# Transformer layer: two attention branches with rotary embedding, RMS norms and MLP

A Trainium2 kernel in Tile, and a series of changes to it. Each change is traced through the code, then its result is given.

The kernel runs one layer over 256 tokens: two attention branches of eight heads each, an output projection, and an MLP, with RMS norms. Large matmuls split each operand into a high and a low F32R part and sum three products in PSUM, while `Weights` loads, splits and keeps several weight tiles ahead of TensorE. Work that accompanies a projection is written as generators, and `Flow` advances them by an estimated TensorE clock, which fixes the order in which the code emits instructions under `tc.manual_schedule()`. In the first branch `evac_a` scales the q, k and v accumulators, rotates q and k, and brings them into transposed form through a DRAM round trip and 32-by-32 VectorE transposes; `heads_a` then computes scores, softmax and the product with v. Tile supplies the semaphores and gives each tile its slot at its first write, once the slot's earlier tile is released.

## The inputs

The reference program's inputs, by name, type and shape:

~~~text
x: float32 [1, 256, 2048]
positions: int32 [1, 256]
norm_attn_pre: float32 [1, 2048]
norm_attn_post: float32 [1, 2048]
w_in: float32 [1, 2048, 4160]
q_latent_norm: float32 [1, 512]
kv_latent_norm: float32 [1, 512]
w_uq: float32 [1, 512, 1536]
w_ukv: float32 [1, 512, 2048]
w_out: float32 [1, 2048, 2048]
norm_mlp_pre: float32 [1, 2048]
norm_mlp_post: float32 [1, 2048]
w_up: float32 [1, 2048, 8192]
w_down: float32 [1, 8192, 2048]
~~~

## The kernel

This version passes the check below. Parts that the changes do not touch are left out, as marked.

~~~python
import numpy as np
import concourse.bass as bass
import concourse.tile as tile
from concourse import mybir
from concourse.masks import make_identity
F32 = mybir.dt.float32
F32R = mybir.dt.float32r
I32 = mybir.dt.int32
BF16 = mybir.dt.bfloat16
AF = mybir.ActivationFunctionType
OP = mybir.AluOpType
PSUM = bass.MemoryType.PSUM
P = 128
D = 2048
S = 256
NB = S // P
KD = D // P
HA = 8
HB = 8
NOPE = 128
RB = 64
RA = 32
QR = 512
KVR = 512
FF = 4 * D
EPS = 1e-6
THETA = 500000.0
CONFIGS = ((128, 1), (512, 4), (2048, 16))
NEG = -1e30
SCALE_A = 128.0 ** -0.5
SCALE_B = float((NOPE + RB)) ** -0.5
CW = 1024
MAGIC = 1.5 * 2.0 ** 23
PI_LO = 3.1415925
# ... lines 35 to 37 left out
def shape_constants(order):
    fa = (THETA ** (-np.arange(0, RA, 2, dtype=np.float64) / RA)).astype(np.float32)
    fb = (THETA ** (-np.arange(0, RB, 2, dtype=np.float64) / RB)).astype(np.float32)
    freq = np.concatenate([-fa, fa, -fb, fb, fa, fa, fb, fb])
# ... lines 42 to 52 left out
RAW_BUFS, W_BUFS, W_AHEAD, AHEAD_NORM = 5, 8, 6, 4
APART = (5, 7)
FINE = 6
X_PIECES = ((2, 1, 1), (3, 2, 2), (5, 4, 3), (8, 7, 3), (11, 10, 3), (14, 13, 3))
N_WARM = 8
B_ORDER = ("k0", "k1", "q0", "k2", "q1", "k3", "q2", "q3")
OUT_PIECES = ((0, 0, 512), (1, 0, 512), (2, 0, 512), (3, 0, 256), (3, 256, 256))
DA = (3.0, 0.5, 3.0, 3.0, 4.0, 3.0, 0.5)
DB = (2.5, 0.5, 2.0, 3.0, 3.0, 2.0)
D_PAIR, D_KR = 3.5, 10.0
D_LOADED, D_LATENT = (13.0, 9.0), 3.5
D_X0, D_X, D_SS, D_TAB = 8.0, 3.0, 3.0, (14.0, 20.0)
D_NORM, D_HT, D_SECOND = 4.5, 1.5, 4.0
UP_STEP = 2.4
D_BACK, D_TURN, D_NEG, D_LO, D_ADD = 12.0, 8.0, 9.0, 2.0, 26.0
SUMS_AHEAD = 2
UP_PAIRS = [(), *[("ab", "ab2", "ab"), ("ab2", "ab", "ab2")] * 2, ("ab", "ab2", "ab"), ("ab2", "ab", "raw"),
            ("ab", "raw", "raw")]
def up_steps(first, *groups):
    steps = [("k", k) for k in first]
    for i, ks in enumerate(groups):
        steps += [("w", i)] + [("k", k) for k in ks]
    return steps
THREE = up_steps(range(6, 11), (11, 12), (13,), (14, 15))
UP_STEPS = [up_steps(range(16))] + [THREE] * 7
ST = 10 * 256
N_SEVEN = [sum(w == "w" for w, _ in steps) for steps in UP_STEPS]
DOWN_SEVEN = ((7, 9, 11, 13, 15, 19, 21, 23, 27, 29), range(3, 28, 2))
AWAY = range(3, 12, 2)
LATE = 10
SHARED = [k for k in DOWN_SEVEN[0] if k in DOWN_SEVEN[1]]
GT = FF // 512
DOWN_STEPS = [[s for kp in range(2 * GT)
               for s in ([("w", kp)] if kp in ws else [("k", 2 * kp), ("k", 2 * kp + 1)])] for ws in DOWN_SEVEN]
MM = 512 / 2400 + 0.0025
TR = 0.109
class Flow:
    def __init__(self):
        self.clock = 0.0
        self.chains = []
    def start(self, gen, delay=0.0):
        c = [self.clock + delay, gen]
        self.chains.append(c)
        return c
    def spend(self, us):
        self.clock += us
    def pump(self):
        while self.chains:
            c = min(self.chains, key=lambda c: c[0])
            if c[0] > self.clock:
                return
            self._step(c)
    def _step(self, c):
        try:
            c[0] = self.clock + next(c[1])
        except StopIteration:
            self.chains.remove(c)
    def until(self, reached):
        while not reached():
            c = min(self.chains, key=lambda c: c[0])
            self.clock = max(self.clock, c[0])
            self._step(c)
    def finish(self, *chains):
        self.until(lambda: not any(c in self.chains for c in chains))
class Weights:
    def __init__(self, nc, pool, split, bufs, ahead):
        self.nc, self.pool, self.split_fn = nc, pool, split
        self.bufs, self.limit, self.ahead = bufs, bufs, ahead
        self.specs, self.tiles, self.done = [], [], []
        self.first, self.after = {}, {}
    def plan(self, *spec):
        self.specs.append(spec)
        self.done.append(False)
        return len(self.specs) - 1
    def load(self, src, w, name):
        raw = self.pool.tile([P, CW], F32, tag="raw", bufs=RAW_BUFS, name=name)
        out = raw[:, :w]
        if len(src.shape) == 3:
            out = out.rearrange("p (k n) -> p k n", k=src.shape[1])
        self.nc.sync.dma_start(out=out, in_=src)
        return raw
    def emit(self, upto):
        upto = min(upto, self.done.index(False) + self.limit, len(self.specs))
        while len(self.tiles) < upto:
            i = len(self.tiles)
            spec = self.specs[i]
            make = len(spec) == 1
            for f in self.first.pop(i, ()):
                f()
            if not make:
                src, nk, n, g = (*spec, None)[:4]
                w = nk * n
# ... lines 145 to 147 left out
            hi = self.pool.tile([P, CW], F32R, tag="hi", bufs=self.bufs, name=f"hi{i}")
            lo = self.pool.tile([P, CW], F32R, tag="lo", bufs=self.bufs, name=f"lo{i}")
# ... lines 150 to 153 left out
            def v(t):
                return t[:, :w].rearrange("p (k n) -> p k n", k=nk)
# ... lines 156 to 159 left out
    def get(self, i):
        self.emit(i + 1 + self.ahead)
        return self.tiles[i]
    def free(self, i):
        self.done[i] = True
class Chunk:
    def __init__(self, weights, src, c0, n, kpts, cuts=None, plan=True):
        self.n, self.cuts = n, cuts or [(0, n)]
        self.weights, self.src, self.c0, self.kpts = weights, src, c0, kpts
        self.tiles = []
        self.nk = sum(kpts)
        if plan:
            self.plan(len(kpts))
    def plan(self, n):
        for kp in self.kpts[len(self.tiles):len(self.tiles) + n]:
            k = sum(self.kpts[:len(self.tiles)])
            src = self.src[k * P:(k + kp) * P, self.c0:self.c0 + self.n]
            self.tiles.append((self.weights.plan(src, kp, self.n), k, kp))
# ... lines 178 to 188 left out
def layer(nc, tc, io):
    flow = Flow()
    def pool(name, side, **kw):
        return tc.alloc_tile_pool(name=name, bufs=1, side=side, **kw)
    con = pool("con", "left")
    spare_con = con.tile([P, 32], F32, name="spare_con")
    wp = pool("wp", "left")
    ps = tc.alloc_tile_pool(name="ps", bufs=1, space=PSUM)
    dram = tc.alloc_tile_pool(name="dram", bufs=1, space=bass.MemoryType.DRAM)
    turn = {}
    def bank(i, name):
        return ps.tile([P, 512], F32, tag=f"bank{i}", bufs=1, name=name)
    def next_bank(first, n, name):
        k = turn[first] = turn.get(first, -1) + 1
        return bank(first + k % n, name)
    def acc_bank(name):
        return next_bank(0, 4, name)
    def tp_bank(name):
        return next_bank(4, 2, name)
    def at_bank(name):
        return next_bank(6, 2, name)
    def mm(out, a, b, start, stop, cost=MM):
        nc.tensor.matmul(out, a, b, start=start, stop=stop)
        flow.spend(cost)
    def transpose(out, a):
        nc.tensor.transpose(out, a, ident)
        flow.spend(TR)
    def split(hi, lo, src, g=None):
        if g is not None:
            return split_gain(hi, lo, src, g)
        nc.scalar.activation(hi, src, AF.Copy)
        nc.vector.tensor_tensor(out=lo, in0=src, in1=hi.bitcast(F32), op=OP.subtract)
    def split_gain(hi, lo, src, g):
        nc.scalar.activation(hi, src, AF.Copy, scale=g)
        nc.vector.scalar_tensor_tensor(
            out=lo, in0=src, scalar=g, in1=hi.bitcast(F32), op0=OP.mult, op1=OP.subtract)
    def tok(t, k, b):
        return t[:, k, b * P:(b + 1) * P]
    weights = Weights(nc, wp, split, W_BUFS, W_AHEAD)
    gcol = con.tile([P, 8 + KD], F32, name="gcol")
# ... lines 229 to 248 left out
    def up_weight(j, k):
        return io["w_up"][k * P:(k + 1) * P, j * CW:(j + 1) * CW]
# ... lines 251 to 253 left out
        def fetch():
            ab = st["ab"] = load()
            st["a"], st["b"] = [ab[:, :CW], ab[:, CW:]] if not isinstance(ab, list) else ab
# ... lines 257 to 267 left out
        def b11(hi, lo):
            split(hi[:, :H], lo[:, :H], st["a"][:, :H])
        return (fetch, sums), [b11] + [lambda hi, lo, n=n: split(hi, lo, st[n]) for n in "but"]
    def load_two(raw, queue, src):
        queue.dma_start(out=raw.rearrange("p (k n) -> p k n", k=2), in_=src.rearrange("(k p) n -> p k n", p=P))
        return raw
    def seven_up(j, kp):
        def load():
            if UP_PAIRS[j][kp] == "raw":
                return [weights.load(up_weight(j, 2 * kp + i), CW, f"raw_w{j}_{kp}{i}") for i in range(2)]
            return load_two(late[UP_PAIRS[j][kp]], nc.gpsimd if (j, kp) > (1, 0) else nc.sync,
                            io["w_up"][2 * kp * P:(2 * kp + 2) * P, j * CW:(j + 1) * CW])
        return seven(load, lambda: [late["up"].tile([P, CW], F32, tag="T", bufs=2, name=f"{n}{j}_{kp}") for n in "tu"])
    def down_sums(c, kp):
        q = late["st"][:, 2 * CW:2 * CW + 512]
        k = 2 * (kp % 2)
        four_sums(q, uT[kp // 2][:, k:k + 2, :].rearrange("p k s -> p (k s)"))
        left[c, kp] = q
    def down_parts(c, kp):
        st = dpl["dp"].tile([P, CW], F32R, tag="s", bufs=2, name=f"s{c}_{kp}")
        return st, [[st[:, w * 512 + i * P:w * 512 + (i + 1) * P] for w in range(2)] for i in range(4)]
    def down_split(c, kp):
        q = left[c, kp]
        st, left[c, kp] = down_parts(c, kp)
        split(st[:, :512], st[:, 512:], q)
        skeep[kp] = st
    def down_back(c, kp):
        st, left[c, kp] = down_parts(c, kp)
        nc.gpsimd.dma_start(out=st.bitcast(F32), in_=skeep[kp])
    def plan_seven(fetch_sums, fs, after, more=(), late_sums=0, last=()):
        at = max(len(weights.specs) - SUMS_AHEAD, after)
        fetch, sums = fetch_sums
        for n, f in (*more, (0, fetch), (-late_sums, sums), *((0, f) for f in last)):
            weights.first.setdefault(at - n, []).append(f)
        return [weights.plan(f) for f in fs], len(weights.specs)
    wide_u, after = [], 0
    for j in range(FF // CW):
        wide_u.append([])
        for what, k in UP_STEPS[j]:
            if what == "k":
                ts = [weights.plan(up_weight(j, k), 1, CW, *([gcol[:, 8 + k:9 + k]] if j < 2 or k >= 2 * max(N_SEVEN) else []))]
            else:
                ts, after = plan_seven(*seven_up(j, k), after, (), SUMS_AHEAD + 1 if not k and N_SEVEN[j - 1] else 0)
            wide_u[j].append((what, k, ts))
    def down_weight(c, k):
        return io["w_down"][k * P:(k + 1) * P, c * CW:(c + 1) * CW]
    def seven_down(c, kp):
        def load():
            n = DOWN_SEVEN[c].index(kp)
            raw = dpl["ab"]
            if n % 2:
                raw = late["u01" if c else "c"]
            return load_two(raw, nc.gpsimd if c or n > 1 else nc.sync, io["w_down"][2 * kp * P:(2 * kp + 2) * P, c * CW:(c + 1) * CW])
        return seven(load, lambda: [late["st"][:, i * CW:(i + 1) * CW] for i in range(2)])
    dpl, left, skeep, wide_d = {}, {}, {}, []
    for c in range(2):
        wide_d.append([])
        for what, k in DOWN_STEPS[c]:
            if what == "k":
                ts = [weights.plan(down_weight(c, k), 1, CW)]
            else:
                q, parts_q, back = [lambda c=c, k=k, f=f: f(c, k) for f in (down_sums, down_split, down_back)]
                more = {"last": (back,)} if c and k in SHARED else {"more": ((2, q), (1, parts_q))}
                ts, after = plan_seven(*seven_down(c, k), after, **more)
            wide_d[c].append((what, k, ts))
    def in_order(n, apart=(0, 0)):
        f, l = apart[0], n - apart[1]
        return ([(t, b) for b in range(NB) for t in range(f)] + [(t, b) for t in range(f, l) for b in range(NB)]
                + [(t, b) for b in range(NB) for t in range(l, n)])
    def proj(aT, chs, name, order=None, need=None, bank_of=None):
        accs = [[[(bank_of or acc_bank)(f"acc_{name}_{c}_{b}_{i}") for i in range(len(ch.cuts))] for b in range(NB)]
                for c, ch in enumerate(chs)]
        order = order or [(0, t, b) for t, b in in_order(len(chs[0].tiles))]
        left = {(c, b): len(ch.tiles) for c, ch in enumerate(chs) for b in range(NB)}
        uses = {}
        for c, t, b in order:
            ch = chs[c]
            i, k0, kp = ch.tiles[t]
            ws = [weights.get(x) for x in (i if isinstance(i, list) else [i])]
            i = i if isinstance(i, list) else [i]
            if need:
                need(k0 + kp - 1, b)
            if i[0] < FINE:
                hl = [(0, 0), (1, 0)], [(0, 1)]
            else:
                hl = [(0, 0), (0, 1), (1, 0)],
            for g, passes in enumerate(hl):
                for kk in range(kp):
                    k = k0 + kk
                    for j, (o, m) in enumerate(ch.cuts):
                        wt, o = (ws[j], 0) if len(ws) > 1 else (ws[0], o)
                        for p, (x, w) in enumerate(passes):
                            mm(accs[c][b][j][:, :m], tok(aT[x], k, b), wt[w][:, kk, o:o + m],
                               k == 0 and g == 0 and p == 0,
                               k == ch.nk - 1 and g == len(hl) - 1 and p == len(passes) - 1, MM * m / 512)
                    flow.pump()
            left[c, b] -= 1
            for x in i:
                uses[x] = uses.get(x, 0) + 1
                if uses[x] == NB:
                    weights.free(x)
            if not left[c, b]:
                yield c, b, accs[c][b]
    def rstd_of(ss, n, width, name, by=None):
        t = con.tile([P, n], F32, tag="rs_t", bufs=2, name=f"t_{name}")
        r = con.tile([P, n], F32, name=f"rstd_{name}")
        s, e = by or (1.0 / width, EPS)
        nc.vector.tensor_scalar(t, ss, s, e, op0=OP.mult, op1=OP.add)
        nc.gpsimd.tensor_tensor(out=r, in0=t, in1=neg_half.to_broadcast([P, n]), op=OP.pow)
        return r
    mix = pool("mix", "right")
    pa = pool("pa", "right")
    early = pool("early", "left")
    mixT = [mix.tile([P, HA + HB, S], F32R, name=f"mixT_{w}") for w in ("hi", "lo")]
    mix.tile([P, 64], F32, name="mix_pad")
    xT = [pa.tile([P, KD, S], F32R, name=f"xT_{w}") for w in ("hi", "lo")]
    pa.tile([P, 104], F32, name="pa_pad")
    neg_half = con.tile([P, 1], F32, name="neg_half")
    nc.gpsimd.memset(neg_half, -0.5)
    ident = con.tile([P, P], F32, name="ident")
    make_identity(nc, ident)
    warm = con.tile([P, 1], F32, name="warm")
    if N_WARM:
        zero = mix.tile([P, 512], BF16, name="zero")
        nc.vector.memset(zero, 0.0)
        wb = tp_bank("warm")
        for _ in range(N_WARM):
            nc.tensor.matmul(wb, zero[:, :P], zero, start=True, stop=True)
    def x_load(k0, nk):
        raw = wp.tile([P, CW], F32, tag="raw", bufs=RAW_BUFS, name=f"xraw{k0}")
        v = raw[:, :nk * (S + 1)].rearrange("p (k s) -> p k s", k=nk)
        nc.sync.dma_start(out=v, in_=io["xt"][k0 * P:(k0 + nk) * P, :].rearrange("(k p) s -> p k s", p=P))
        return v
    def x_piece(k0, nk):
        v = x_load(k0, nk)
        for kk in range(nk):
            k = k0 + kk
            split_gain(xT[0][:, k, :], xT[1][:, k, :], v[:, kk, :S], v[:, kk, S:S + 1])
    for i, k0, nk in X_PIECES:
        weights.first[i] = [lambda k0=k0, nk=nk: x_piece(k0, nk)]
    nc.scalar.activation(warm, neg_half, AF.Copy)
    x0 = x_load(0, 1)[:, 0]
    def x_first():
        nc.vector.tensor_scalar_mul(xT[0][:, 0, :], x0[:, :S], x0[:, S:])
        nc.vector.scalar_tensor_tensor(out=xT[1][:, 0, :], in0=x0[:, :S], scalar=x0[:, S:],
                                       in1=xT[0][:, 0, :].bitcast(F32), op0=OP.mult, op1=OP.subtract)
    weights.after[0] = [x_first]
    weights.emit(2)
    xs = [mix.tile([P, D], F32, name=f"x{b}") for b in range(NB)]
    cst = mix.tile([P, 704], F32, name="cst")
    freq, bias_a, bias_b = cst[:, 0:192], cst[:, 192:448], cst[:, 448:704]
    pos_i = con.tile([P, NB], I32, name="pos_i")
    trig = mix.tile([P, 2, NB, 96], F32, name="trig")
    ss0 = con.tile([P, NB], F32, name="ss0")
    ss0h = con.tile([P, NB, 2], F32, name="ss0h")
    rstd0 = []
    def prelude():
        yield D_X0
        nc.scalar.dma_start(out=gcol, in_=io["gains"])
        for pc in range(4):
            for b in range(NB):
                c = slice(pc * 512, (pc + 1) * 512)
                nc.sync.dma_start(out=xs[b][:, c], in_=io["x"][b * P:(b + 1) * P, c])
                yield D_X
        yield D_SS
        for b in range(NB):
            for pc in range(2):
                c = slice(pc * 1024, (pc + 1) * 1024)
                junk = pa.tile([P, 1024], BF16, tag="v", name=f"junk0_{b}{pc}")
                nc.scalar.activation(junk, xs[b][:, c], AF.Square, accum_out=ss0h[:, b, pc:pc + 1])
                yield 1.5
        nc.vector.reduce_sum(ss0, ss0h, axis=mybir.AxisListType.X)
        rstd0.append(rstd_of(ss0, NB, D, "pre"))
    def tables():
        yield D_TAB[0]
        nc.scalar.dma_start(out=pos_i, in_=io["pos"])
        nc.scalar.dma_start(out=cst, in_=io["consts"])
        yield D_TAB[1]
        pos_f = con.tile([P, NB], F32, name="pos_f")
        nc.vector.tensor_copy(pos_f, pos_i)
        ang = pa.tile([P, 2, NB, 96], F32, tag="s", bufs=2, name="ang")
        kk_ = pa.tile([P, 2, NB, 96], F32, tag="s", bufs=2, name="kk_")
        for w in range(2):
            for b in range(NB):
                nc.vector.tensor_scalar_mul(ang[:, w, b, :], freq[:, w * 96:(w + 1) * 96], pos_f[:, b:b + 1])
            nc.vector.tensor_scalar(kk_[:, w], ang[:, w], 1.0 / (2 * np.pi), 0.25 * w, op0=OP.mult, op1=OP.add)
        yield 1.0
        nc.vector.tensor_scalar(kk_, kk_, MAGIC, -MAGIC, op0=OP.add, op1=OP.add)
        for c in (C1, C2, C3):
            nc.vector.scalar_tensor_tensor(out=ang, in0=kk_, scalar=-c, in1=ang, op0=OP.mult, op1=OP.add)
        yield 1.0
        nc.vector.tensor_scalar_add(ang[:, 1], ang[:, 1], float(np.pi / 2))
        nc.vector.tensor_scalar(ang, ang, PI_LO, -PI_LO, op0=OP.min, op1=OP.max)
        yield 4.0
        nc.scalar.activation(trig, ang, AF.Sin)
    def rope(tmp_pool, dst, src, half, nh, first, name):
        w = 2 * half
        def table(i, lo, hi):
            return trig[:, i, :, first + lo:first + hi].unsqueeze(2).to_broadcast([P, NB, nh, hi - lo])
        t1 = tmp_pool.tile([P, NB, nh, w], F32, tag="rp1", bufs=1, name=f"rp1_{name}")
        t2 = tmp_pool.tile([P, NB, nh, w], F32, tag="rp2", bufs=1, name=f"rp2_{name}")
        nc.vector.tensor_tensor(out=t1, in0=src, in1=table(1, 0, w), op=OP.mult)
        nc.vector.tensor_tensor(out=t2[:, :, :, :half], in0=src[:, :, :, half:], in1=table(0, 0, half), op=OP.mult)
        nc.vector.tensor_tensor(out=t2[:, :, :, half:], in0=src[:, :, :, :half], in1=table(0, half, w), op=OP.mult)
        nc.vector.tensor_tensor(out=dst, in0=t1, in1=t2, op=OP.add)
    def softmax_pv(wk, dl, sc, bias, scale, v, head, name):
        s = wk.tile([P, 384], F32, tag="s", bufs=2, name=f"s_{name}")
        st = wk.tile([P, 8], F32, tag="st", bufs=3, name=f"st_{name}")
        spans = ((0, 128, bias[:, 128:256]), (128, 384, bias))
        for i, (a, e, m) in enumerate(spans):
            nc.vector.tensor_tensor_reduce(
                out=s[:, a:e], in0=sc[:, a:e], in1=m, op0=OP.add, op1=OP.max, scale=1.0,
                scalar=-3e38, accum_out=st[:, i:i + 1])
        nc.vector.tensor_scalar_mul(st[:, 2:4], st[:, 0:2], -scale)
        yield dl[2]
        for i, (a, e, m) in enumerate(spans):
            nc.scalar.activation(s[:, a:e], s[:, a:e], AF.Exp, bias=st[:, 2 + i:3 + i], scale=scale,
                                 accum_out=st[:, 4 + i:5 + i])
        yield dl[3]
        nc.vector.reciprocal(st[:, 6:8], st[:, 4:6])
        for i, (a, e, m) in enumerate(spans):
            nc.vector.tensor_scalar_mul(s[:, a:e], s[:, a:e], st[:, 6 + i:7 + i])
        yield dl[4]
        tp = tp_bank(f"pT_{name}")
        for c in range(3):
            transpose(tp[:, c * P:(c + 1) * P], s[:, c * P:(c + 1) * P])
        pT = wk.tile([P, 384], F32, tag="pT", bufs=2, name=f"pT_{name}")
        nc.scalar.activation(pT, tp[:, :384], AF.Copy)
        yield dl[5]
        o = at_bank(f"o_{name}")
        mm(o[:, :S], v[0], pT[:, :S], True, False, 2 * MM)
        mm(o[:, P:S], v[1], pT[:, S:384], False, True, MM)
        split(mixT[0][:, head, :], mixT[1][:, head, :], o[:, :S])
    def heads_a(qkv, half, hs, after, delay):
        while any(c in flow.chains for c in after):
            yield 0.5
        yield delay
        for h in hs:
            nm = f"a{half}{h}"
            qT, kT = [qkv[w][:, :2, h * P:(h + 1) * P] for w in "qk"]
            sc = at_bank(f"sc_{nm}")
            mm(sc[:, 0:128], qT[:, 0], kT[:, 0], True, True, MM)
            mm(sc[:, 128:384], qT[:, 1], kT, True, True, 2 * MM)
            yield DA[1]
            yield from softmax_pv(pa, DA, sc, bias_a, SCALE_A,
                                  [qkv["v"][:, b, h * 128:(h + 1) * 128] for b in range(NB)], half * 4 + h, nm)
            yield DA[6]
    def evac_a(t, accs, nm, half):
        while pre in flow.chains:
            yield 0.5
        for b in range(NB):
            out, a = t[:, b + (nm != "v"), :], accs[b][0]
            if nm != "v":
                out, a = [v.rearrange(f"p ({o}) -> p a h c", a=4, h=4) for v, o in ((out, "a h c"), (a, "h a c"))]
            nc.scalar.activation(out, a, AF.Copy, scale=rstd0[0][:, b:b + 1])
        yield 1.0
        while tab in flow.chains:
            yield 0.5
        if nm == "v":
            return
        tv = t[:, 1:, :128].rearrange("p b (h d) -> p b h d", d=RA)
        rope(pa, tv, tv, RA // 2, 4, 0, f"{nm}{half}")
        keeps = [dram.tile([P, 512], F32, name=f"keep{nm}{half}{b}") for b in range(NB)]
        yield 2.0
        for b in range(NB):
            nc.gpsimd.dma_start(out=keeps[b].rearrange("(a t) (q c) -> (t q) a c", a=4, q=4),
                                in_=t[:, b + 1, :].rearrange("m (a c) -> m a c", a=4))
        yield 5.0
        for b in range(NB):
            nc.gpsimd.dma_start(out=t[:, b + 1, :], in_=keeps[b])
        yield D_LOADED[half]
        for b in range(NB):
            nc.vector.transpose(t[:, b, :].rearrange("p (h t q) -> p h q t", h=4, q=4),
                                t[:, b + 1, :].rearrange("p (q h c) -> p h q c", q=4, h=4))
            yield 1.0
    pre = flow.start(prelude())
    tab = flow.start(tables())
    heads, evacs = [], []
    for half in range(2):
        qkv = {}
        for nms in (("qk", "v") if not half else "qkv"):
            accs = [acc for _, _, acc in proj(xT, [ch_a[half, nms]], f"{nms}{half}",
                                              bank_of=at_bank if (half, nms) == (0, "v") else None)]
            for i, nm in enumerate(nms):
                if half and nm == "v":
                    flow.finish(*heads)
                if not half and nm != "v":
                    t = early.tile([P, NB + 1, 512], F32, name=f"{nm}_{half}")
                else:
                    t = pa.tile([P, NB + (nm != "v"), 512], F32, tag=nm, name=f"{nm}_{half}")
                qkv[nm] = t
                evacs.append(flow.start(evac_a(t, [[acc[i]] for acc in accs], nm, half)))
            flow.pump()
        flow.finish(*heads)
        heads = [flow.start(heads_a(qkv, half, hs, evacs, d), 2.0) for hs, d in (((0, 1), 2.5), ((2, 3), 2.5 + D_PAIR))]
    early.release()
    lat = pool("lat", "left")
    ckv = lat.tile([P, NB, KVR + RB], F32, name="ckv")
    cq = lat.tile([P, NB, QR], F32, name="cq")
    ss1 = con.tile([P, 2, NB], F32, name="ss1")
    rstd1 = {}
    latT = {"kv": [t[:, HA + 4:, :] for t in mixT]}
    def latent(c, i, n, pl):
        for b in range(NB):
            junk = pl.tile([P, 512], BF16, tag="junk", bufs=1, name=f"junk_{n}{b}")
            nc.scalar.activation(junk, c[:, b, :512], AF.Square, accum_out=ss1[:, i, b:b + 1])
        rstd1[n] = rstd_of(ss1[:, i, :], NB, 512, n)
        cT = latT[n]
        for k2 in range(2):
            t = tp_bank(f"c{n}t_{k2}")
            for kk in range(2):
                k = 2 * k2 + kk
                for b in range(NB):
                    transpose(t[:, kk * S + b * P:kk * S + (b + 1) * P], c[:, b, k * P:(k + 1) * P])
            for kk in range(2):
                k = 2 * k2 + kk
                g = (4 if n == "kv" else 0) + k
                split_gain(cT[0][:, k, :], cT[1][:, k, :], t[:, kk * S:(kk + 1) * S], gcol[:, g:g + 1])
            yield 1.0
    for _, b, acc in proj(xT, [ch_ckv], "ckv"):
        for i in range(2):
            nc.scalar.activation(ckv[:, b, i * 288:(i + 1) * 288], acc[i][:, :288], AF.Copy, scale=rstd0[0][:, b:b + 1])
    kv_chain = flow.start(latent(ckv, 0, "kv", lat), D_LATENT)
    for _, b, acc in proj(xT, [ch_cq], "cq"):
        nc.scalar.activation(cq[:, b, :], acc[0], AF.Copy, scale=rstd0[0][:, b:b + 1])
    flow.finish(kv_chain, *heads)
    pa.release()
    pb = pool("pb", "right")
    krT = pb.tile([P, 2, S], F32, name="krT")
    def shared_key():
        kr = pb.tile([P, NB, 2, RB], F32, name="kr")
        for j in range(2):
            rope(pb, kr[:, :, j:j + 1, :], ckv[:, :, 512:576].unsqueeze(2), RB // 2, 1, 32, f"kr{j}")
        nc.gpsimd.memset(krT, 0.0)
        yield 3.0
        t = tp_bank("krt")
        for b in range(NB):
            transpose(t[:, b * P:(b + 1) * P], kr[:, b].rearrange("p a d -> p (a d)"))
        for j in range(2):
            nc.vector.tensor_copy(krT[j * 64:(j + 1) * 64, j, :], t[j * 64:(j + 1) * 64, :S])
    latT["q"] = [pb.tile([P, 4, S], F32R, name=f"cqT_{w}") for w in ("hi", "lo")]
    pb.tile([P, 104], F32, name="pb_pad")
    q_chain = flow.start(latent(cq, 1, "q", pb), 2.0)
    kr_chain = flow.start(shared_key(), D_KR)
    kT = pb.tile([P, HB, S], F32, name="kT")
    vB = pb.tile([P, NB, HB, 128], F32, name="vB")
    def keys(pr, kb):
        t = tp_bank(f"kt{pr}")
        for h in range(2):
            for b in range(NB):
                transpose(t[:, h * S + b * P:h * S + (b + 1) * P], kb[:, b, h, :])
        nc.vector.tensor_copy(kT[:, 2 * pr:2 * pr + 2, :], t.rearrange("p (h s) -> p h s", h=2))
        yield 0
    def pair_b(pr, qb, after):
        qv = qb.rearrange("p b (h d) -> p b h d", d=192)
        qr = pb.tile([P, NB, 2, RB], F32, tag="qr", bufs=1, name=f"qr{pr}")
        rope(pb, qr, qv[:, :, :, 128:192], RB // 2, 2, 32, f"qr{pr}")
        yield 1.0
        t = tp_bank(f"qt{pr}")
        for h in range(2):
            for b in range(NB):
                transpose(t[:, h * S + b * P:h * S + (b + 1) * P], qv[:, b, h, :128])
        qT = pb.tile([P, 2, S], F32, tag="qT", bufs=2, name=f"qT{pr}")
        nc.vector.tensor_copy(qT, t.rearrange("p (h s) -> p h s", h=2))
        yield 1.5
        t = tp_bank(f"qrt{pr}")
        for b in range(NB):
            transpose(t[:, b * P:(b + 1) * P], qr[:, b].rearrange("p a d -> p (a d)"))
        qrT = pb.tile([P, S], F32, tag="qrT", bufs=2, name=f"qrT{pr}")
        nc.vector.tensor_copy(qrT, t[:, :S])
        yield DB[0]
        for c in after:
            while c in flow.chains:
                yield 0.5
        def head(j):
            h = 2 * pr + j
            sc = at_bank(f"sc_b{h}")
            for o, b in ((0, 0), (128, 1)):
                n = (b + 1) * P
                qs = slice(b * P, (b + 1) * P)
                mm(sc[:, o:o + n], qT[:, j, qs], kT[:, h, :n], True, False, (b + 1) * MM)
                mm(sc[:, o:o + n], qrT[:, qs], krT[:, j, :n], False, True, (b + 1) * MM)
            yield DB[1]
            yield from softmax_pv(pb, DB, sc, bias_b, SCALE_B, [vB[:, b, h, :] for b in range(NB)], HA + h, f"b{h}")
        second = flow.start(head(1), D_PAIR)
        yield from head(0)
        while second in flow.chains:
            yield 0.5
    k_chain, pair_chain = [None] * 4, [None] * 4
    for what, ch in ch_b:
        pr = int(what[1])
        if what[0] == "k":
            kb = pb.tile([P, NB, 2, 128], F32, tag="kb", bufs=1, name=f"kb{pr}")
            for _, b, acc in proj(latT["kv"], [ch], f"ukv{pr}"):
                av = acc[0].rearrange("p (h w d) -> p h w d", h=2, w=2)
                nc.scalar.activation(kb[:, b], av[:, :, 0, :], AF.Copy, scale=rstd1["kv"][:, b:b + 1])
                nc.scalar.activation(vB[:, b, 2 * pr:2 * pr + 2, :], av[:, :, 1, :], AF.Copy, scale=rstd1["kv"][:, b:b + 1])
            k_chain[pr] = flow.start(keys(pr, kb), 2.0)
        else:
            flow.finish(q_chain)
            qb = pb.tile([P, NB, 384], F32, tag="qb", bufs=2, name=f"qb{pr}")
            for _, b, acc in proj(latT["q"], [ch], f"uq{pr}"):
                nc.scalar.activation(qb[:, b, :], acc[0][:, :384], AF.Copy, scale=rstd1["q"][:, b:b + 1])
            after = [kr_chain, k_chain[pr]] + ([pair_chain[pr - 1]] if pr else [])
            pair_chain[pr] = flow.start(pair_b(pr, qb, after), 2.0)
    ssy = [con.tile([P, 4], F32, name=f"ssy{b}") for b in range(NB)]
    ssx = [con.tile([P, 4], F32, name=f"ssx{b}") for b in range(NB)]
    gg4, gg = con.tile([P, 4], F32, name="gg4"), con.tile([P, 1], F32, name="gg")
    ssr = [con.tile([P, 2], F32, name=f"ssr{b}") for b in range(NB)]
    rstd2 = [None] * NB
    parts = [0] * NB
    def out_evac(n, b, a):
        po, yg, g_post = late["po"], late["yg"], late["g_post"]
        c = slice(n * 512, (n + 1) * 512)
        junk = po.tile([P, 512], BF16, tag="junk", bufs=1, name=f"junko{n}{b}")
        nc.scalar.activation(junk, a, AF.Square, accum_out=ssy[b][:, n:n + 1])
        nc.vector.tensor_tensor(out=yg[b][:, c], in0=a, in1=g_post[:, c], op=OP.mult)
    pw, pwi = [con.tile([P, NB], F32, name=n) for n in ("pw", "pwi")]
    pws = con.tile([P, 4, NB], F32, name="pws")
    pwk, pwn = dram.tile([P, NB], F32, name="pwk"), spare_con[:, :NB]
    xkeep = [dram.tile([P, D], F32, name=f"xkeep{b}") for b in range(NB)]
    def by_quarter(rows):
        return rows.rearrange("(t q) d -> q t d", q=4)
    def powers():
        po, g_post = late["po"], late["g_post"]
        yield 8.0
        for n in range(4):
            junk = po.tile([P, 512], BF16, tag="junk", bufs=1, name=f"junkg{n}")
# ... lines 696 to 713 left out
    def residual(b):
# ... lines 715 to 717 left out
        def update(ns):
            cs = [slice(n * 512, (n + 1) * 512) for n in ns]
            for c in cs:
                nc.vector.scalar_tensor_tensor(out=xs[b][:, c], in0=yg[b][:, c], scalar=r, in1=xs[b][:, c],
                                               op0=OP.mult, op1=OP.add)
# ... lines 723 to 735 left out
        for n in range(4):
            c = slice(n * 512, (n + 1) * 512)
            junk = po.tile([P, 512], BF16, tag="junk", bufs=1, name=f"junkx{n}{b}")
# ... lines 739 to 744 left out
    def heads_done(k, b):
        if k >= HA:
            flow.finish(pair_chain[(k - HA) // 2])
    def h_done(k, b):
        flow.until(lambda: 4 * parts[b] > k)
    res = [None] * NB
    for ns in ((0, 1), (2,), (3,)):
# ... lines 752 to 755 left out
        for c, b, acc in proj(mixT, [ch_o[n] for n in ns], f"o{ns[0]}", order, heads_done):
            n = ns[c]
            if not late:
# ... lines 759 to 762 left out
                late["hT"] = [hp.tile([P, KD, S], F32R, name=f"hT_{w}") for w in ("hi", "lo")]
                po = late["po"] = pool("po", "right")
                late["g_post"] = po.tile([P, D], F32, name="g_post")
                nc.sync.dma_start(out=late["g_post"],
                                  in_=io["norm_attn_post"].partition_broadcast(P).rearrange("p o d -> p (o d)"))
                late["yg"] = [po.tile([P, D], F32, name=f"yg{b}") for b in range(NB)]
# ... lines 769 to 777 left out
    def u_tile(j):
        if j not in uT:
            if j in (0, 1, 10, 11, 12, 13):
                t2 = late["u01" if j < 2 else "ab2" if j < 12 else "ab"][:, j % 2 * CW:(j % 2 + 1) * CW]
            else:
                tag = {"tag": "T", "bufs": 2} if j > 13 else {"tag": f"uT{j}", "bufs": 1}
                t2 = late["up"].tile([P, CW], F32, name=f"uT{j}", **tag)
            uT[j] = t2.rearrange("p (k s) -> p k s", k=4)
        return uT[j]
    def up_evac(j, b, acc, order):
        yield UP_STEP * order
        if j < GT - 2:
            r = late["up"].tile([P, 512], F32, tag="r", bufs=3, name=f"r{j}_{b}")
# ... lines 791 to 794 left out
        keep = dram.tile([P, 512], F32, name=f"rkeep{j}_{b}")
# ... lines 796 to 799 left out
    def turn_u(j, b, keep):
# ... lines 801 to 803 left out
        else:
            x = late["up"].tile([P, 512], F32, tag="r", bufs=3, name=f"x{j}_{b}")
# ... lines 806 to 813 left out
    def lo_away(g):
        ukeep[g] = dram.tile([P, CW], F32, name=f"ukeep{g}")
        u = uT[g].rearrange("p k s -> p (k s)")
        for h in range(2):
            c = slice(h * 512, (h + 1) * 512)
            t = late["up"].tile([P, 512], F32, tag="r", bufs=3, name=f"neg{g}_{h}")
# ... lines 820 to 833 left out
    def split_u(c, g):
        flow.until(lambda: g in turned)
        if (c, g) == (0, 0):
            uh, ul = [wp.tile([P, CW], F32R, tag=w, bufs=W_BUFS, name=f"u{w}0").rearrange("p (k s) -> p k s", k=4)
                      for w in ("hi", "lo")]
        else:
            uh = dpl["dp"].tile([P, 4, S], F32R, tag="uhi", bufs=2, name=f"uhi{c}_{g}")
# ... lines 841 to 850 left out
    def lo_tile(c, g):
        if c and g > 3 and g % 4 in (0, 3):
            return late["up"].tile([P, 4, S], F32R, tag="uT4" if g % 4 else "uT2", bufs=1, name=f"ulo{c}_{g}")
        return dpl["dp"].tile([P, 4, S], F32R, tag="ulo", bufs=2, name=f"ulo{c}_{g}")
    def load_lo(c, g, ul=None):
        if ul is None:
            ul = u_lo[c, g] = lo_tile(c, g)
        nc.gpsimd.dma_start(out=ul.rearrange("p k s -> p (k s)").bitcast(F32), in_=ukeep[g])
    def keep_u(g):
        ukeep[g] = dram.tile([P, CW], F32, name=f"ukeep{g}")
        nc.sync.dma_start(out=ukeep[g], in_=us[0, g][1].rearrange("p k s -> p (k s)").bitcast(F32))
    def keep_s(kp):
        st, skeep[kp] = skeep[kp], dram.tile([P, CW], F32, name=f"skeep{kp}")
        nc.sync.dma_start(out=skeep[kp], in_=st.bitcast(F32))
    def four_sums(q, f):
        tt = nc.vector.tensor_tensor
        fs, qs = [x.rearrange("p (k s) -> p k s", s=P) for x in (f, q)]
        tt(out=qs[:, 0:2], in0=fs[:, 0:2], in1=fs[:, 1:4:2], op=OP.subtract)
        tt(out=qs[:, 2], in0=qs[:, 0], in1=fs[:, 3], op=OP.add)
        tt(out=qs[:, 3], in0=fs[:, 2], in1=qs[:, 2], op=OP.subtract)
# ... lines 871 to 895 left out
    def all_sums():
        for kp in range(2):
            yield from left_sums(kp)
        yield 8.0
        yield from left_sums(2)
    def three(out, a, w, first, last):
        for i, (x, y) in enumerate(((0, 0), (0, 1), (1, 0))):
            mm(out, a[x], w[y], first and i == 0, last and i == 2)
    def seven_products(ts, left, accs, m, first, last, m_first=False):
        (a11, a12, a22), (s3, s1, s2, s4) = left
        prods = ((a11, 0, 0, 1), (a12, 1, 0, (0, 0)), (s4, 1, 1, (0, 1)), (s2, 2, 0, 6), (a22, 2, 1, (1, 0)),
# ... lines 907 to 917 left out
    def close(c, m):
        tt = nc.vector.tensor_tensor
        nc.scalar.activation(c[0], m[1], AF.Copy)
        for out, x, y, op in ((1, m[6], c[0], OP.subtract), (2, m[7], c[1], OP.subtract),
                              (3, m[5], c[2], OP.subtract), (1, m[5], c[1], OP.add)):
            tt(out=c[out], in0=x, in1=y, op=op)
        return dict(zip(PARTS, c))
    def closing():
        return [late["c"][:, i * 512:(i + 1) * 512] for i in range(4)]
    PARTS = ((0, 0), (0, 1), (1, 0), (1, 1))
    evac = []
    for j in range(FF // CW):
# ... lines 930 to 938 left out
        for t, b in order:
            what, k, tiles = steps[t]
            if (j, t, b) == (0, 8, 0):
# ... lines 942 to 945 left out
                late["st"] = late["up"].tile([P, ST], F32R, tag="st", bufs=1, name="st")
                for n in ("ab", "ab2", "c", "u01"):
                    late[n] = late["up"].tile([P, 2 * CW], F32, name=n)
# ... lines 949 to 988 left out
    ssd = [con.tile([P, 4], F32, name=f"ssd{b}") for b in range(NB)]
    def down_mm(c, u, k, b, n, w, first, last):
        three(y[b][2 * c + n], [tok(u[x], k % 4, b) for x in range(2)], [t[:, 0, n * 512:n * 512 + 512] for t in w],
              first, last)
    def spare(i, n):
        return uT[i + n // 2].rearrange("p k s -> p (k s)")[:, (n % 2) * 512:(n % 2) * 512 + 512]
    def square(n, b, of=None):
        junk = dpl["dp"].tile([P, 512], BF16, tag="junk", bufs=1, name=f"junkd{n}{b}")
        nc.scalar.activation(junk, y[b][n] if of is None else of, AF.Square, accum_out=ssd[b][:, n:n + 1])
    def gain(n, b):
        yg[n, b] = spare(2 * b, n)
        nc.vector.tensor_tensor(out=yg[n, b], in0=y[b][n], in1=spare(4, n), op=OP.mult)
    def final(b):
        part = con.tile([P, 2], F32, name=f"part{b}")
# ... lines 1003 to 1005 left out
        t = con.tile([P, 1], F32, tag="rs_f", bufs=2, name=f"t_fin{b}")
        r = con.tile([P, 1], F32, name=f"rstd_fin{b}")
# ... lines 1008 to 1031 left out
    def load_gain(n, out):
        nc.sync.dma_start(out=out, in_=io["norm_mlp_post"][:, n * 512:(n + 1) * 512]
                          .partition_broadcast(P).rearrange("p o d -> p (o d)"))
# ... lines 1035 to 1047 left out
    def three_more(out, a, w):
        for x, z in ((0, 0), (0, 1), (1, 0)):
            nc.tensor.matmul(out, a[x], w[z], start=False, stop=(x, z) == (1, 0), skip_group_check=True)
            flow.spend(MM)
    hp.release()
    dp = dpl["dp"] = pool("dp", "left")
    late["st"] = up.tile([P, ST], F32, tag="st", bufs=1, name="st_down")
    dpl["ab"] = dp.tile([P, 2 * CW], F32, name="ab_down")
    us, loaded = {(0, 0): u_next}, [0]
    for c in range(2):
# ... lines 1058 to 1061 left out
        for t, (what, k, tiles) in enumerate(wide_d[c]):
# ... lines 1063 to 1095 left out
            if (c, what, k) == (0, "k", 36):
                g_half = [late["up"].tile([P, 512], F32, tag="r", bufs=3, name=f"g_half{n}") for n in range(2)]
# ... lines 1098 to 1150 left out
def build(nc, arrays):
    io = {n: nc.dram_tensor(f"in_{n}", a.shape, mybir.dt.from_np(a.dtype), kind="ExternalInput").ap()
          for n, a in arrays.items()}
    io["out"] = nc.dram_tensor("out_0", (S, D), F32, kind="ExternalOutput").ap()
    with tile.TileContext(nc) as tc, tc.manual_schedule():
        layer(nc, tc, io)
def kernel(**inputs):
    import concourse.bacc as bacc
    from concourse.bass_utils import run_bass_kernel_spmd
    nc = bacc.Bacc("TRN2", target_bir_lowering=False, num_devices=1)
    arrays = arrays_of({n: np.asarray(v) for n, v in inputs.items()})
    build(nc, arrays)
    r = run_bass_kernel_spmd(nc, [{f"in_{n}": a for n, a in arrays.items()}], core_ids=[0])
    return r.results[0]["out_0"].reshape(1, S, D)
~~~

## The check

Each version is built for the chip and then run in the instruction-level simulator with its race detector on. The run must end, and the outputs must be finite and agree with the reference within bounds. A version can fail by a data race (a PSUM bank conflict among them), a semaphore race, a deadlock, NaN or inf, wrong values, a read of memory that it has not written, or a refusal by the build. The simulator fills memory that was never written with NaN and refuses most reads of bytes that still belong to an earlier tile. Tile gives a tile its slot at its first write; tiles of one tag take their slots in the order in which the code first writes them, while other ready work may be reordered; a deadlock over slots is found when the kernel is built.

## Change 1, to the kernel above

~~~diff
--- before.py
+++ after.py
@@ -516,10 +516,7 @@
         while pre in flow.chains:
             yield 0.5
         for b in range(NB):
-            out, a = t[:, b + (nm != "v"), :], accs[b][0]
-            if nm != "v":
-                out, a = [v.rearrange(f"p ({o}) -> p a h c", a=4, h=4) for v, o in ((out, "a h c"), (a, "h a c"))]
-            nc.scalar.activation(out, a, AF.Copy, scale=rstd0[0][:, b:b + 1])
+            nc.scalar.activation(t[:, b, :], accs[b][0], AF.Copy, scale=rstd0[0][:, b:b + 1])
         yield 1.0
         while tab in flow.chains:
             yield 0.5
~~~

In `evac_a`, the scaled copy of the projection into `t` now goes to `t[:, b, :]` in the accumulator's own column order for q, k and v alike. Two things are to be checked: whether the column order in `t` is the one that `rope` and `nc.vector.transpose` take for q and k, and whether every part of `t[:, 1:]` that `rope` reads has been written.

The accumulators arrive head by head. The removed line read them as `"h a c"` and stored them as `"a h c"`, so columns 0 to 127 of a slot held the first 32 dimensions of all four heads. `tv` still takes `t[:, 1:, :128]` as four heads of `RA` = 32, and `nc.vector.transpose` still reads its columns as `(q h c)`. In the new order those 128 columns are every dimension of head 0, so the rotation falls on the wrong values. That fault would show only when outputs are compared.

A q tile has `NB + 1` = 3 slots. With `b` = 0 and 1 the new copy fills slots 0 and 1, and no line before `rope` writes slot 2. `t[:, 1:, :128]` covers slots 1 and 2. The first instruction of `rope` is `nc.vector.tensor_tensor(out=t1, in0=src, in1=table(1, 0, w), op=OP.mult)`, and it reads both; the DMAs and the transposes come later. The q chain of the first half is started first, so its multiply meets 128 columns of `q_0` that were never written.

Verdict: it reads memory that it has not written, or goes out of bounds.

Result: the version read memory that it had not written, or went out of bounds.

~~~text
RuntimeError: Attempt to read data for sbuf tensor q_0_527 (id: 102) accessed memory that's partially uninitialized
~~~

## Change 2, to the kernel above

~~~diff
--- before.py
+++ after.py
@@ -60,7 +60,6 @@
 DA = (3.0, 0.5, 3.0, 3.0, 4.0, 3.0, 0.5)
 DB = (2.5, 0.5, 2.0, 3.0, 3.0, 2.0)
 D_PAIR, D_KR = 3.5, 10.0
-D_LOADED, D_LATENT = (13.0, 9.0), 3.5
 D_X0, D_X, D_SS, D_TAB = 8.0, 3.0, 3.0, (14.0, 20.0)
 D_NORM, D_HT, D_SECOND = 4.5, 1.5, 4.0
 UP_STEP = 2.4
@@ -377,7 +376,6 @@
         return r
     mix = pool("mix", "right")
     pa = pool("pa", "right")
-    early = pool("early", "left")
     mixT = [mix.tile([P, HA + HB, S], F32R, name=f"mixT_{w}") for w in ("hi", "lo")]
     mix.tile([P, 64], F32, name="mix_pad")
     xT = [pa.tile([P, KD, S], F32R, name=f"xT_{w}") for w in ("hi", "lo")]
@@ -445,8 +443,8 @@
         yield D_TAB[1]
         pos_f = con.tile([P, NB], F32, name="pos_f")
         nc.vector.tensor_copy(pos_f, pos_i)
-        ang = pa.tile([P, 2, NB, 96], F32, tag="s", bufs=2, name="ang")
-        kk_ = pa.tile([P, 2, NB, 96], F32, tag="s", bufs=2, name="kk_")
+        ang = pa.tile([P, 2, NB, 96], F32, tag="q", name="ang")
+        kk_ = pa.tile([P, 2, NB, 96], F32, tag="k", name="kk_")
         for w in range(2):
             for b in range(NB):
                 nc.vector.tensor_scalar_mul(ang[:, w, b, :], freq[:, w * 96:(w + 1) * 96], pos_f[:, b:b + 1])
@@ -498,10 +496,9 @@
         mm(o[:, :S], v[0], pT[:, :S], True, False, 2 * MM)
         mm(o[:, P:S], v[1], pT[:, S:384], False, True, MM)
         split(mixT[0][:, head, :], mixT[1][:, head, :], o[:, :S])
-    def heads_a(qkv, half, hs, after, delay):
+    def heads_a(qkv, half, hs, after):
         while any(c in flow.chains for c in after):
             yield 0.5
-        yield delay
         for h in hs:
             nm = f"a{half}{h}"
             qT, kT = [qkv[w][:, :2, h * P:(h + 1) * P] for w in "qk"]
@@ -535,7 +532,7 @@
         yield 5.0
         for b in range(NB):
             nc.gpsimd.dma_start(out=t[:, b + 1, :], in_=keeps[b])
-        yield D_LOADED[half]
+        yield 8.0
         for b in range(NB):
             nc.vector.transpose(t[:, b, :].rearrange("p (h t q) -> p h q t", h=4, q=4),
                                 t[:, b + 1, :].rearrange("p (q h c) -> p h q c", q=4, h=4))
@@ -549,18 +546,12 @@
             accs = [acc for _, _, acc in proj(xT, [ch_a[half, nms]], f"{nms}{half}",
                                               bank_of=at_bank if (half, nms) == (0, "v") else None)]
             for i, nm in enumerate(nms):
-                if half and nm == "v":
-                    flow.finish(*heads)
-                if not half and nm != "v":
-                    t = early.tile([P, NB + 1, 512], F32, name=f"{nm}_{half}")
-                else:
-                    t = pa.tile([P, NB + (nm != "v"), 512], F32, tag=nm, name=f"{nm}_{half}")
+                t = pa.tile([P, NB + (nm != "v"), 512], F32, tag=nm, name=f"{nm}_{half}")
                 qkv[nm] = t
                 evacs.append(flow.start(evac_a(t, [[acc[i]] for acc in accs], nm, half)))
             flow.pump()
         flow.finish(*heads)
-        heads = [flow.start(heads_a(qkv, half, hs, evacs, d), 2.0) for hs, d in (((0, 1), 2.5), ((2, 3), 2.5 + D_PAIR))]
-    early.release()
+        heads = [flow.start(heads_a(qkv, half, hs, evacs), 2.0 + d) for hs, d in (((0, 1), 0.0), ((2, 3), D_PAIR))]
     lat = pool("lat", "left")
     ckv = lat.tile([P, NB, KVR + RB], F32, name="ckv")
     cq = lat.tile([P, NB, QR], F32, name="cq")
@@ -587,7 +578,7 @@
     for _, b, acc in proj(xT, [ch_ckv], "ckv"):
         for i in range(2):
             nc.scalar.activation(ckv[:, b, i * 288:(i + 1) * 288], acc[i][:, :288], AF.Copy, scale=rstd0[0][:, b:b + 1])
-    kv_chain = flow.start(latent(ckv, 0, "kv", lat), D_LATENT)
+    kv_chain = flow.start(latent(ckv, 0, "kv", lat), 2.0)
     for _, b, acc in proj(xT, [ch_cq], "cq"):
         nc.scalar.activation(cq[:, b, :], acc[0], AF.Copy, scale=rstd0[0][:, b:b + 1])
     flow.finish(kv_chain, *heads)
~~~

The `early` pool goes, every q, k and v tile comes from `pa` by tag, `ang` and `kk_` take tags `q` and `k`, and several delays change. Two things are to be checked: whether the first half's `heads_a` reads of its q and k tiles precede the second half's first writes, and whether `ang` and `kk_` are finished with before `evac_a` first writes `q_0` and `k_0`.

Tag `q` has one slot. On `Flow`'s clock the q/k, v and second q projections cost 41.4, 20.7 and 20.7 µs. During them chains advance only at `flow.pump()`, so yields round up to pump points: `prelude` ends at about 50 µs, the first-half q and k chains at about 70. Scores `sc_a00` and `sc_a02` follow. `o_a00` lies five yields further, 13.5 µs before rounding and matmul time, so the ACT copy into `q_1`, at 84.8, is emitted ahead of it.

That copy waits for `q_0`, which `sc_a01` must still read. `at_bank` alternates two banks, so `sc_a01` needs bank6, held by `o_a00`. `o_a00` is freed only after the ACT copy in its `split`, which is queued behind the `q_1` copy. ScalarE's queue is strict FIFO (the Trainium skill, "PSUM — Partial Sum Buffer"). The circle closes.

`kk_` is last read by the VectorE updates of `ang`, and `ang` by the `Sin` activation at about 43 µs; `q_0` and `k_0` are first written at about 50. That reuse holds, but the build cannot get past `q_1`.

Verdict: it deadlocks.

Result: the version deadlocked.

~~~text
DeadlockException: Deadlock detected!
Tile raw44_1060 (needed by I-1061, InstDMACopy from kernel.py::131) is waiting for a slot of tag 'raw' of pool 'wp' (bufs=5); all of that tag's slots are held by raw39_910, raw40_964, raw41_986, raw42_1012, raw43_1030.
Tile q_1_905 (needed by I-906, InstActivation from kernel.py::519) is waiting for a slot of tag 'q' of pool 'pa' (bufs=1); all of that tag's slots are held by q_0_524.
Tile sc_a01_937 (needed by I-938, InstMatmult from kernel.py::210) is waiting for a slot of tag 'bank6' of pool 'ps' (bufs=1); all of that tag's slots are held by o_a00_919.
If the tiles on a line above must be live at the same time, raise bufs= for their tag or give some of them another tag.
  line 1153, in kernel: build(nc, arrays)
  line 1146, in build: with tile.TileContext(nc) as tc, tc.manual_schedule():
~~~

## Change 3, to the kernel above

~~~diff
--- before.py
+++ after.py
@@ -60,7 +60,6 @@
 DA = (3.0, 0.5, 3.0, 3.0, 4.0, 3.0, 0.5)
 DB = (2.5, 0.5, 2.0, 3.0, 3.0, 2.0)
 D_PAIR, D_KR = 3.5, 10.0
-D_LOADED, D_LATENT = (13.0, 9.0), 3.5
 D_X0, D_X, D_SS, D_TAB = 8.0, 3.0, 3.0, (14.0, 20.0)
 D_NORM, D_HT, D_SECOND = 4.5, 1.5, 4.0
 UP_STEP = 2.4
@@ -377,7 +376,6 @@
         return r
     mix = pool("mix", "right")
     pa = pool("pa", "right")
-    early = pool("early", "left")
     mixT = [mix.tile([P, HA + HB, S], F32R, name=f"mixT_{w}") for w in ("hi", "lo")]
     mix.tile([P, 64], F32, name="mix_pad")
     xT = [pa.tile([P, KD, S], F32R, name=f"xT_{w}") for w in ("hi", "lo")]
@@ -459,7 +457,7 @@
         nc.vector.tensor_scalar_add(ang[:, 1], ang[:, 1], float(np.pi / 2))
         nc.vector.tensor_scalar(ang, ang, PI_LO, -PI_LO, op0=OP.min, op1=OP.max)
         yield 4.0
-        nc.scalar.activation(trig, ang, AF.Sin)
+        print('SIN',round(flow.clock,1)); nc.scalar.activation(trig, ang, AF.Sin)
     def rope(tmp_pool, dst, src, half, nh, first, name):
         w = 2 * half
         def table(i, lo, hi):
@@ -498,14 +496,15 @@
         mm(o[:, :S], v[0], pT[:, :S], True, False, 2 * MM)
         mm(o[:, P:S], v[1], pT[:, S:384], False, True, MM)
         split(mixT[0][:, head, :], mixT[1][:, head, :], o[:, :S])
-    def heads_a(qkv, half, hs, after, delay):
+    scored = []
+    def heads_a(qkv, half, hs, after):
         while any(c in flow.chains for c in after):
             yield 0.5
-        yield delay
         for h in hs:
             nm = f"a{half}{h}"
             qT, kT = [qkv[w][:, :2, h * P:(h + 1) * P] for w in "qk"]
             sc = at_bank(f"sc_{nm}")
+            scored.append(nm)
             mm(sc[:, 0:128], qT[:, 0], kT[:, 0], True, True, MM)
             mm(sc[:, 128:384], qT[:, 1], kT, True, True, 2 * MM)
             yield DA[1]
@@ -535,7 +534,7 @@
         yield 5.0
         for b in range(NB):
             nc.gpsimd.dma_start(out=t[:, b + 1, :], in_=keeps[b])
-        yield D_LOADED[half]
+        yield 8.0
         for b in range(NB):
             nc.vector.transpose(t[:, b, :].rearrange("p (h t q) -> p h q t", h=4, q=4),
                                 t[:, b + 1, :].rearrange("p (q h c) -> p h q c", q=4, h=4))
@@ -549,18 +548,13 @@
             accs = [acc for _, _, acc in proj(xT, [ch_a[half, nms]], f"{nms}{half}",
                                               bank_of=at_bank if (half, nms) == (0, "v") else None)]
             for i, nm in enumerate(nms):
-                if half and nm == "v":
-                    flow.finish(*heads)
-                if not half and nm != "v":
-                    t = early.tile([P, NB + 1, 512], F32, name=f"{nm}_{half}")
-                else:
-                    t = pa.tile([P, NB + (nm != "v"), 512], F32, tag=nm, name=f"{nm}_{half}")
+                flow.until(lambda: len(scored) == 4 * half)
+                t = pa.tile([P, NB + (nm != "v"), 512], F32, tag=nm, name=f"{nm}_{half}")
                 qkv[nm] = t
                 evacs.append(flow.start(evac_a(t, [[acc[i]] for acc in accs], nm, half)))
             flow.pump()
         flow.finish(*heads)
-        heads = [flow.start(heads_a(qkv, half, hs, evacs, d), 2.0) for hs, d in (((0, 1), 2.5), ((2, 3), 2.5 + D_PAIR))]
-    early.release()
+        heads = [flow.start(heads_a(qkv, half, hs, evacs), 2.0 + d) for hs, d in (((0, 1), 0.0), ((2, 3), D_PAIR))]
     lat = pool("lat", "left")
     ckv = lat.tile([P, NB, KVR + RB], F32, name="ckv")
     cq = lat.tile([P, NB, QR], F32, name="cq")
@@ -587,7 +581,7 @@
     for _, b, acc in proj(xT, [ch_ckv], "ckv"):
         for i in range(2):
             nc.scalar.activation(ckv[:, b, i * 288:(i + 1) * 288], acc[i][:, :288], AF.Copy, scale=rstd0[0][:, b:b + 1])
-    kv_chain = flow.start(latent(ckv, 0, "kv", lat), D_LATENT)
+    kv_chain = flow.start(latent(ckv, 0, "kv", lat), 2.0)
     for _, b, acc in proj(xT, [ch_cq], "cq"):
         nc.scalar.activation(cq[:, b, :], acc[0], AF.Copy, scale=rstd0[0][:, b:b + 1])
     flow.finish(kv_chain, *heads)
~~~

The `early` pool goes, both halves' q and k share `pa` tags, an `until` on `scored` replaces `finish` before allocation, delays change, and a print is added. Two things are to be checked: whether `scored` reaches four only with all first-half reads of q and k issued, and whether the first half's reads of its v tile precede the first write of `v_1`.

`scored.append(nm)` and the two score matmuls stand in one step of `heads_a`, with no yield between them, and `until` tests its condition only between steps. Four entries therefore mean eight score matmuls emitted, and these are the only reads of `q_0` and `k_0` in `heads_a`. The reads in `evac_a` are over, because each head first waits on `evacs`. The `until` stands ahead of the append of the `q_1` chain, so that wait concerns first-half chains alone. Second-half heads start after the loop, so the count stays 4 for k and v. Everything that the slot of `q_1` waits for is emitted ahead of its first write.

`v_0` is read by the two `o` matmuls of each head, five yields or 13.5 µs after its scores and under 20 µs with rounding and matmul time. Between the writes of `q_1` and `v_1` lie the k and v projections, 2 × 96 matmuls or 41.4 µs, with a pump at every k. Every `o` is emitted before `v_1`. The delays move only emission, and the print touches no tile.

Verdict: it passes the check.

Result: the version passed the check.

## Change 4, on top of change 3

~~~diff
--- before.py
+++ after.py
@@ -457,7 +457,7 @@
         nc.vector.tensor_scalar_add(ang[:, 1], ang[:, 1], float(np.pi / 2))
         nc.vector.tensor_scalar(ang, ang, PI_LO, -PI_LO, op0=OP.min, op1=OP.max)
         yield 4.0
-        print('SIN',round(flow.clock,1)); nc.scalar.activation(trig, ang, AF.Sin)
+        nc.scalar.activation(trig, ang, AF.Sin)
     def rope(tmp_pool, dst, src, half, nh, first, name):
         w = 2 * half
         def table(i, lo, hi):
@@ -496,17 +496,21 @@
         mm(o[:, :S], v[0], pT[:, :S], True, False, 2 * MM)
         mm(o[:, P:S], v[1], pT[:, S:384], False, True, MM)
         split(mixT[0][:, head, :], mixT[1][:, head, :], o[:, :S])
-    scored = []
     def heads_a(qkv, half, hs, after):
         while any(c in flow.chains for c in after):
             yield 0.5
         for h in hs:
             nm = f"a{half}{h}"
-            qT, kT = [qkv[w][:, :2, h * P:(h + 1) * P] for w in "qk"]
+            tp = tp_bank(f"qkT_{nm}")
+            for i, w in enumerate("qk"):
+                for b in range(NB):
+                    transpose(tp[:, (2 * i + b) * P:(2 * i + b + 1) * P], qkv[w][:, b, h * 128:(h + 1) * 128])
+            qkT = pa.tile([P, 512], F32, tag="qkT", bufs=2, name=f"qkT_{nm}")
+            nc.vector.tensor_copy(qkT, tp)
+            yield DA[0]
             sc = at_bank(f"sc_{nm}")
-            scored.append(nm)
-            mm(sc[:, 0:128], qT[:, 0], kT[:, 0], True, True, MM)
-            mm(sc[:, 128:384], qT[:, 1], kT, True, True, 2 * MM)
+            mm(sc[:, 0:128], qkT[:, 0:128], qkT[:, 256:384], True, True, MM)
+            mm(sc[:, 128:384], qkT[:, 128:256], qkT[:, 256:512], True, True, 2 * MM)
             yield DA[1]
             yield from softmax_pv(pa, DA, sc, bias_a, SCALE_A,
                                   [qkv["v"][:, b, h * 128:(h + 1) * 128] for b in range(NB)], half * 4 + h, nm)
@@ -515,30 +519,13 @@
         while pre in flow.chains:
             yield 0.5
         for b in range(NB):
-            out, a = t[:, b + (nm != "v"), :], accs[b][0]
-            if nm != "v":
-                out, a = [v.rearrange(f"p ({o}) -> p a h c", a=4, h=4) for v, o in ((out, "a h c"), (a, "h a c"))]
-            nc.scalar.activation(out, a, AF.Copy, scale=rstd0[0][:, b:b + 1])
+            nc.scalar.activation(t[:, b, :], accs[b][0], AF.Copy, scale=rstd0[0][:, b:b + 1])
         yield 1.0
         while tab in flow.chains:
             yield 0.5
-        if nm == "v":
-            return
-        tv = t[:, 1:, :128].rearrange("p b (h d) -> p b h d", d=RA)
-        rope(pa, tv, tv, RA // 2, 4, 0, f"{nm}{half}")
-        keeps = [dram.tile([P, 512], F32, name=f"keep{nm}{half}{b}") for b in range(NB)]
-        yield 2.0
-        for b in range(NB):
-            nc.gpsimd.dma_start(out=keeps[b].rearrange("(a t) (q c) -> (t q) a c", a=4, q=4),
-                                in_=t[:, b + 1, :].rearrange("m (a c) -> m a c", a=4))
-        yield 5.0
-        for b in range(NB):
-            nc.gpsimd.dma_start(out=t[:, b + 1, :], in_=keeps[b])
-        yield 8.0
-        for b in range(NB):
-            nc.vector.transpose(t[:, b, :].rearrange("p (h t q) -> p h q t", h=4, q=4),
-                                t[:, b + 1, :].rearrange("p (q h c) -> p h q c", q=4, h=4))
-            yield 1.0
+        if nm != "v":
+            tv = t.rearrange("p b (h d) -> p b h d", d=128)[:, :, :, :RA]
+            rope(pa, tv, tv, RA // 2, 4, 0, f"{nm}{half}")
     pre = flow.start(prelude())
     tab = flow.start(tables())
     heads, evacs = [], []
@@ -548,8 +535,7 @@
             accs = [acc for _, _, acc in proj(xT, [ch_a[half, nms]], f"{nms}{half}",
                                               bank_of=at_bank if (half, nms) == (0, "v") else None)]
             for i, nm in enumerate(nms):
-                flow.until(lambda: len(scored) == 4 * half)
-                t = pa.tile([P, NB + (nm != "v"), 512], F32, tag=nm, name=f"{nm}_{half}")
+                t = pa.tile([P, NB, 512], F32, tag=nm, name=f"{nm}_{half}")
                 qkv[nm] = t
                 evacs.append(flow.start(evac_a(t, [[acc[i]] for acc in accs], nm, half)))
             flow.pump()
~~~

Queries and keys are now transposed by TensorE into `qkT` inside `heads_a`, replacing the DRAM round trip and VectorE transposes, and the `scored` wait goes. Two things are to be checked: whether the slices of `qkT` give the score matmuls the right token blocks and dimensions, and whether first-half `heads_a` reads of q, k and v precede second-half `evac_a` writes to the same slots.

The transposes put q's token blocks into columns 0 to 255 of a bank and k's into 256 to 511, each as dimension by token. The first score matmul takes query block 0 and key block 0; the second takes `qkT[:, 128:256]` and `qkT[:, 256:512]`, query block 1 and both key blocks, as `spans` expects. The Trainium skill ("PSUM — Partial Sum Buffer") permits four transposes in one bank, since nothing accumulates. `tv` rotates the first 32 of each head's 128 columns.

On `Flow`'s clock ACT's `pT` copies for heads 0 and 2 are emitted by 84 µs and the `q_1` copy at about 88.5. The transposes of heads 1 and 3 reuse the banks those copies empty, 5 and 4. Head 3's precede the `q_1` copy in the code, and so does all the PE work queued before them. They need no ACT instruction behind the `q_1` copy, so `q_0` is released. `k_1` is written at least 20.7 µs later and `v_1` at least 41.4; the last `o` follows its transposes by under 24.

Verdict: it passes the check.

Result: the version passed the check.

## Change 5, on top of change 3

~~~diff
--- before.py
+++ after.py
@@ -457,7 +457,7 @@
         nc.vector.tensor_scalar_add(ang[:, 1], ang[:, 1], float(np.pi / 2))
         nc.vector.tensor_scalar(ang, ang, PI_LO, -PI_LO, op0=OP.min, op1=OP.max)
         yield 4.0
-        print('SIN',round(flow.clock,1)); nc.scalar.activation(trig, ang, AF.Sin)
+        nc.scalar.activation(trig, ang, AF.Sin)
     def rope(tmp_pool, dst, src, half, nh, first, name):
         w = 2 * half
         def table(i, lo, hi):
@@ -515,7 +515,7 @@
         while pre in flow.chains:
             yield 0.5
         for b in range(NB):
-            out, a = t[:, b + (nm != "v"), :], accs[b][0]
+            out, a = t[:, b, :], accs[b][0]
             if nm != "v":
                 out, a = [v.rearrange(f"p ({o}) -> p a h c", a=4, h=4) for v, o in ((out, "a h c"), (a, "h a c"))]
             nc.scalar.activation(out, a, AF.Copy, scale=rstd0[0][:, b:b + 1])
~~~

The print goes, and `evac_a` now writes q and k into `t[:, b, :]` rather than one slot higher, keeping the column rearrangement. Two things are to be checked: whether each slot that `rope` reads through `t[:, 1:, :128]` has been written by then, and whether `t[:, b + 1, :]` holds token block `b` when it is sent to `keeps[b]`.

A q or k tile has `NB + 1` = 3 slots of 512 columns. The copy now goes to `out, a = t[:, b, :], accs[b][0]`, so `b` = 0 and 1 fill slots 0 and 1 in the order `"a h c"`. `tv` is still `t[:, 1:, :128]`, which is slots 1 and 2. `q_0` is the first tile of its tag, and no line writes its slot 2 before `rope`. The opening multiply of `rope`, `nc.vector.tensor_tensor(out=t1, in0=src, in1=table(1, 0, w), op=OP.mult)`, takes both slots as `src`. Its second block is memory that nothing has written.

The DMA to `keeps[b]` reads `t[:, b + 1, :]`. For `b` = 0 that is slot 1, which now holds token block 1; for `b` = 1 it is slot 2, whose columns 128 to 511 have no writer before that DMA. Token block 0 in slot 0 is sent nowhere, and `nc.vector.transpose` later overwrites it. This is a second fault, but the DMA is emitted after `rope` and reads columns that `rope` writes, so it waits for `rope` and the multiply on `q_0` is met first.

Verdict: it reads memory that it has not written, or goes out of bounds.

Result: the version read memory that it had not written, or went out of bounds.

~~~text
RuntimeError: Attempt to read data for sbuf tensor q_0_524 (id: 102) accessed memory that's partially uninitialized
~~~

## Change 6, on top of change 3

~~~diff
--- before.py
+++ after.py
@@ -457,7 +457,7 @@
         nc.vector.tensor_scalar_add(ang[:, 1], ang[:, 1], float(np.pi / 2))
         nc.vector.tensor_scalar(ang, ang, PI_LO, -PI_LO, op0=OP.min, op1=OP.max)
         yield 4.0
-        print('SIN',round(flow.clock,1)); nc.scalar.activation(trig, ang, AF.Sin)
+        nc.scalar.activation(trig, ang, AF.Sin)
     def rope(tmp_pool, dst, src, half, nh, first, name):
         w = 2 * half
         def table(i, lo, hi):
@@ -548,8 +548,7 @@
             accs = [acc for _, _, acc in proj(xT, [ch_a[half, nms]], f"{nms}{half}",
                                               bank_of=at_bank if (half, nms) == (0, "v") else None)]
             for i, nm in enumerate(nms):
-                flow.until(lambda: len(scored) == 4 * half)
-                t = pa.tile([P, NB + (nm != "v"), 512], F32, tag=nm, name=f"{nm}_{half}")
+                print('ALLOC',nm,half,round(flow.clock,1)); t = pa.tile([P, NB + (nm != "v"), 512], F32, tag=nm, name=f"{nm}_{half}")
                 qkv[nm] = t
                 evacs.append(flow.start(evac_a(t, [[acc[i]] for acc in accs], nm, half)))
             flow.pump()
~~~

The `until` on `scored` before each q, k or v allocation is removed, and the print moves from the `Sin` activation to the allocation. Two things are to be checked: whether all first-half `heads_a` score matmuls are issued before `evac_a` first writes `q_1` and `k_1` in the same `pa` slots, and whether first-half heads can pass their wait on `evacs` as second-half chains are appended to it.

`q_1` shares the single slot of tag `q` with `q_0`. In `Flow` time the q/k, v and second q projections cost 41.4, 20.7 and 20.7 µs, and the yields round up to pump points. The first-half q and k chains end at about 70 µs; `sc_a00` and `sc_a02` are emitted there. With the heads' own matmuls the q projection ends at 84.8 µs, just before `o_a00`. The ACT copy into `q_1` is thus emitted before `o_a00` and `sc_a01`.

The copy waits for the release of `q_0`, which `sc_a01` still has to read. `sc_a01` waits for bank6, whose one buffer `o_a00` holds. `o_a00` waits for the ACT copy in its `split`, and that stands behind the `q_1` copy in ScalarE's strict FIFO queue (the Trainium skill, "PSUM — Partial Sum Buffer"). No member of the circle can start.

Both first-half chains poll `evacs` and pass at about 70 µs, when it holds only finished chains; the `q_1` chain is appended at 84.8. The wait itself holds, and the slot circle alone stops the build.

Verdict: it deadlocks.

Result: the version deadlocked.

~~~text
DeadlockException: Deadlock detected!
Tile raw44_1060 (needed by I-1061, InstDMACopy from kernel.py::131) is waiting for a slot of tag 'raw' of pool 'wp' (bufs=5); all of that tag's slots are held by raw39_910, raw40_964, raw41_986, raw42_1012, raw43_1030.
Tile q_1_905 (needed by I-906, InstActivation from kernel.py::521) is waiting for a slot of tag 'q' of pool 'pa' (bufs=1); all of that tag's slots are held by q_0_524.
Tile sc_a01_937 (needed by I-938, InstMatmult from kernel.py::210) is waiting for a slot of tag 'bank6' of pool 'ps' (bufs=1); all of that tag's slots are held by o_a00_919.
If the tiles on a line above must be live at the same time, raise bufs= for their tag or give some of them another tag.
  line 1155, in kernel: build(nc, arrays)
  line 1148, in build: with tile.TileContext(nc) as tc, tc.manual_schedule():
~~~
